# A change to a kernel

A Trainium2 kernel in Tile. Each change is traced through the code before it is run; then its result is given, and at the end why.

## The inputs

From the reference program:

~~~python
D_MODEL = 1024
BATCH = 1
SEQ = 512
DEPTH = 1
NSA_HEADS = 8
NSA_KV_GROUPS = 2
NSA_HEAD_DIM = 64
NSA_WIDTH = NSA_HEADS * NSA_HEAD_DIM
NSA_KV_WIDTH = NSA_KV_GROUPS * NSA_HEAD_DIM
CMP_LEN = 32
CMP_STRIDE = 16
CMP_HIDDEN = 256
SEL_BLOCK = 64
SEL_TOPN = 16
WINDOW = 512
Q_BLOCK = 128
ROPE_THETA = 500000.0
ROPE_DIM = NSA_HEAD_DIM // 4
RET_HEADS = 4
RET_QK_DIM = 128
RET_V_DIM = 256
RET_QK_WIDTH = RET_HEADS * RET_QK_DIM
RET_V_WIDTH = RET_HEADS * RET_V_DIM
RET_CHUNK = 128
RET_ROPE_BASE = 10000.0
RMS_EPS = 1e-6
GN_EPS = 1e-6
PROJ_SIZES = (
    NSA_WIDTH,
    NSA_KV_WIDTH,
    NSA_KV_WIDTH,
    NSA_KV_WIDTH,
    NSA_KV_WIDTH,
    NSA_KV_WIDTH,
    NSA_KV_WIDTH,
    NSA_HEADS * 3,
    NSA_WIDTH,
    RET_QK_WIDTH,
    RET_QK_WIDTH,
    RET_V_WIDTH,
    RET_V_WIDTH,
    D_MODEL,
    D_MODEL,
)
PROJ_TOTAL = sum(PROJ_SIZES)
kernel_name = "hybrid_nsa_retention_gated_block"
_drawn_inputs = setup_inputs
def setup_inputs(seed: int = 0) -> dict:
    key = jax.random.key(seed)
    ks = jax.random.split(key, 16)
    f32 = jnp.float32
    nrm = lambda k, shape, fan_in: jax.random.normal(k, shape, f32) * (fan_in ** -0.5)
    cmp_in = CMP_LEN * NSA_HEAD_DIM
    return {
        "x": jax.random.normal(ks[0], (BATCH, SEQ, D_MODEL), f32),
        "norm_pre": 1.0 + 0.05 * jax.random.normal(ks[1], (D_MODEL,), f32),
        "w_in": nrm(ks[2], (D_MODEL, PROJ_TOTAL), D_MODEL),
        "b_nsa_gate": 0.1 * jax.random.normal(ks[3], (NSA_HEADS * 3,), f32),
        "cmp_pe_k": 0.02 * jax.random.normal(ks[4], (CMP_LEN, NSA_HEAD_DIM), f32),
        "cmp_w1_k": nrm(ks[5], (cmp_in, CMP_HIDDEN), cmp_in),
        "cmp_w2_k": nrm(ks[6], (CMP_HIDDEN, NSA_HEAD_DIM), CMP_HIDDEN),
        "cmp_pe_v": 0.02 * jax.random.normal(ks[7], (CMP_LEN, NSA_HEAD_DIM), f32),
        "cmp_w1_v": nrm(ks[8], (cmp_in, CMP_HIDDEN), cmp_in),
        "cmp_w2_v": nrm(ks[9], (CMP_HIDDEN, NSA_HEAD_DIM), CMP_HIDDEN),
        "w_nsa_o": nrm(ks[10], (NSA_WIDTH, D_MODEL), NSA_WIDTH),
        "w_ret_o": nrm(ks[11], (RET_V_WIDTH, D_MODEL), RET_V_WIDTH),
        "w_out": nrm(ks[12], (D_MODEL, D_MODEL), D_MODEL),
        "norm_post": 1.0 + 0.05 * jax.random.normal(ks[13], (D_MODEL,), f32),
    }
def setup_inputs(seed=0):
    import zlib
    import numpy as np
    out = dict(_drawn_inputs(seed))
    spreads = {}
    factors = {'b_nsa_gate': 8.0, 'cmp_pe_k': 64.0, 'cmp_pe_v': 8.0}
    for name, (base, spread) in spreads.items():
        noise = np.random.default_rng([zlib.crc32(name.encode()), seed]).standard_normal(out[name].shape)
        drawn = base * np.exp(spread * noise) if base else spread * noise
        out[name] = __import__('jax').numpy.asarray(drawn.astype(out[name].dtype))
    for name, factor in factors.items():
        out[name] = (out[name] * factor).astype(out[name].dtype)
    return out
~~~

## The kernel

This version passes the check below. Parts that the changes do not touch are left out, as marked.

~~~python
from contextlib import ExitStack
import numpy as np
import concourse.bass as bass
import concourse.tile as tile
from concourse import mybir
from concourse._compat import with_exitstack
from concourse.masks import make_identity
FT = mybir.dt.float32
FR = mybir.dt.float32r
BF = mybir.dt.bfloat16
AF = mybir.ActivationFunctionType
OP = mybir.AluOpType
AX = mybir.AxisListType
PSUM = bass.MemoryType.PSUM
P = 128
SEQ, D = 512, 1024
NT = SEQ // P
KD = D // P
NEG = -3.0e38
GH = [1.0 - 2.0 ** (-5.0 - h) for h in range(4)]
C_Q, C_A, C_C, C_Z = 0, 512, 1024, 1304
C_QR, C_KR, C_VR, C_ZR, C_MA, C_MB = 1816, 2328, 2840, 3864, 4888, 5912
NR, NW = 4, 9
PLAN = (("Z", 0), ("MA", 0), ("ZR", 0), ("QK", 0), ("VR", 0), ("PAIR", 1), ("VR", 1),
        ("MB", 0), ("NO", 0), ("RO", 0), ("MA", 1), ("NO", 1), ("MB", 1), ("RO", 1))
SEVEN = (("MA", 1), ("MB", 1))
MAIN = 9
LAG, PE_LAG = 55.0, 60.0
TAIL = {"act": 110.0, "dve": 82.0, "pool": 45.0}
MARGIN = 50.0
MARGINS = {"tail_m": 250.0, "tail_qk": 250.0, "att_cmp": 0.0, "att_head": 100.0, "tail_q": 0.0, "tail_zr": 0.0, "split_lo": 100.0, "zr_end": 150.0, "tail_z": 400.0, "splitter": 250.0, "qk_end": 250.0, "ret": 20.0, "x_split": 400.0}
SOON = 2
PSOON = 3
ISSUE = 8.0
SLACK = 700.0
WAKE = 7
SIGN, SIGN_LAG = 4, 22000.0
HOLD_C = 1200.0
EARLY = 1300.0
HOLD = 800.0
OSUMS = (1, 0, 0, 0, 1, 0, 0, 0)
FIRST, NEXT, BESIDE = 6, 19, 4000.0
DVE_BIAS = 500
class Order:
    def __init__(self):
        self.now = 0.0
        self.eng = {"act": 0.0, "dve": 0.0, "pool": 0.0, "dma": 0.0}
        self.ring = 500.0
        self.flying = [0.0] * 8
        self.moving = 0.0
        self.port = 0.0
        self.after = 0.0
        self.cos, self.n = [], 0
        self.flags = set()
    def spawn(self, gen, prio):
        self.cos.append([prio, self.n, 0.0, gen])
        self.n += 1
    def need(self, *names):
        return lambda: all(n in self.flags for n in names)
    def pe(self, cost, r=0.0, after=0.0):
        cost += 0.0 if after else self.after
        self.after = after
        self.now = max(self.now, r + LAG) + cost
        return self.now + 170.0
    def begin(self, e, r=0.0, port=False):
        return max(self.eng[e], r + LAG, self.port if port else 0.0)
    def op(self, e, cost, r=0.0, port=False):
        self.eng[e] = self.begin(e, r, port) + cost + ISSUE
        if port:
            self.port = self.eng[e]
        return self.eng[e] + TAIL[e]
    def dma(self, nbytes, r=0.0, n=1):
        for _ in range(n):
            self.ring = max(self.ring, r + LAG, self.flying.pop(0) + LAG) + 475
            self.beside = self.ring < self.moving
            self.eng["dma"] = max(self.eng["dma"], self.ring + 625) + nbytes / n / (190.0 if self.beside else 380.0)
            self.flying.append(self.eng["dma"] + 910 + BESIDE * self.beside)
        return self.flying[-1]
    def sums(self, e, ns):
        self.moving = max(self.moving, e) + ns
    def run(self):
        while self.cos:
            best = None
            for c in sorted(self.cos, key=lambda c: (c[0]() if callable(c[0]) else c[0], c[1])):
                w, e = c[2] if isinstance(c[2], tuple) else (c[2], None)
                if callable(w):
                    if not w():
                        continue
                    w = 0.0
# ... lines 90 to 92 left out
                if w <= self.now:
                    best = c
                    break
                if best is None or w < best_w:
                    best, best_w = c, w
            assert best is not None, f"nothing can be issued {[c[3].__name__ for c in self.cos]} {sorted(self.flags)}"
            if isinstance(best[2], tuple):
                self.now = max(self.now, best[2][0] + LAG, self.eng[best[2][1]] - SLACK)
            elif not callable(best[2]):
                self.now = max(self.now, best[2] + LAG)
            try:
                best[2] = next(best[3])
                if best[2] is None:
                    best[2] = 0.0
            except StopIteration:
                self.cos.remove(best)
class Ring:
    def __init__(self, items, lag=0.0):
        self.free, self.lag = [(0.0, x) for x in items], lag
    def get(self):
        while not self.free:
            yield lambda: bool(self.free)
        r, x = self.free.pop(0)
        yield r + self.lag
        return x
    def put(self, x, r=0.0):
        self.free.append((r, x))
@with_exitstack
def block_kernel(ctx: ExitStack, tc, x, xT, x0s, ws, small, w2s, norm_post, rope_r, dmask, out):
    nc = tc.nc
    V, S, G, T, DMA = nc.vector, nc.scalar, nc.gpsimd, nc.tensor, nc.sync
    sp = ctx.enter_context(tc.tile_pool(name="small", bufs=1))
    cp = ctx.enter_context(tc.tile_pool(name="const", bufs=1))
    wp = ctx.enter_context(tc.tile_pool(name="wts", bufs=1))
    hp_ = ctx.enter_context(tc.tile_pool(name="hT", bufs=1))
    bp = ctx.enter_context(tc.tile_pool(name="big", bufs=1))
    rp = ctx.enter_context(tc.tile_pool(name="raw", bufs=1))
    dp = ctx.enter_context(tc.tile_pool(name="sums", bufs=1, space=bass.MemoryType.DRAM))
    ep = ctx.enter_context(tc.tile_pool(name="end", bufs=1))
    pp = ctx.enter_context(tc.tile_pool(name="ps", bufs=1, space=PSUM))
    ctx.enter_context(tc.manual_schedule())
    arena_l = bp.tile([P, 28 * 256], FT, name="arena_l", tag="low")
    arena_f = bp.tile([P, 14 * 256], FT, name="arena_f")
    arena_r = bp.tile([P, 70 * 256], FR, name="arena_r")
    def at(kb, n, dt=FT):
        o = int(kb * 256)
        if dt == FR:
            return arena_r[:, o:o + n]
        assert o >= 28 * 256 or o + n <= 28 * 256
        return arena_f[:, o - 28 * 256:o - 28 * 256 + n] if o >= 28 * 256 else arena_l[:, o:o + n]
    def f(ap):
        return ap.bitcast(FT)
    banks = [pp.tile([P, 512], FT, name=f"bank{i}") for i in range(8)]
    ACC, PS, PT, PO = (Ring(b, PE_LAG) for b in (banks[0:2], banks[2:4], banks[4:6], banks[6:8]))
    od = Order()
    def size(a):
        n = 1
        for k in a.shape[1:]:
            n *= k
        return n
    def far(a):
        return a.space == PSUM
    def near(*aps):
        return not any(far(a) for a in aps)
    def part(a, ns):
        return ns if far(a) and a.shape[0] < P else 0
    def act_ns(o, i, k=0):
        return 0.833 * size(o) + (51 + part(i, 110) if far(i) else 93) + 93 * k
    def copy_ns(o, i, k=0):
        return (1.042 if far(i) else 0.521) * size(o) + 69 + 61 * k + part(i, 93)
    def lazy(*vals):
        return sum(v is not None and not isinstance(v, (int, float)) for v in vals)
    def act(o, i, func=AF.Copy, r=0.0, **kw):
        S.activation(o, i, func, **kw)
        return od.op("act", act_ns(o, i, lazy(kw.get("bias"), kw.get("scale"))) + (95 if "accum_out" in kw else 0), r)
    def cp_any(o, i, r=0.0):
        cd = copy_ns(o, i)
        if od.begin("act", r) + act_ns(o, i) <= od.begin("dve", r, near(i)) + cd + DVE_BIAS:
            return act(o, i, r=r)
        V.tensor_copy(o, i)
        return od.op("dve", cd, r, near(i))
    def tt(o, a, b, op, r=0.0, e="dve"):
        (V if e == "dve" else G).tensor_tensor(o, a, b, op=op)
        if op == OP.pow:
            return od.op(e, 300 + 164 * size(o), r, True)
        return od.op(e, (1.042 * size(o) + 69 + max(part(a, 93), part(b, 93))) if e == "dve" else (2.36 * size(o) + 77), r, e == "pool" or near(o, a, b))
    def ts(o, a, s1, s2, op0, op1=None, r=0.0):
        if op1 is None:
            V.tensor_scalar(o, a, s1, None, op0=op0)
        else:
            V.tensor_scalar(o, a, s1, s2, op0=op0, op1=op1)
        return od.op("dve", copy_ns(o, a, lazy(s1, s2)), r, near(o, a))
    def stt(o, a, s, b, op0, op1, r=0.0):
        V.scalar_tensor_tensor(o, a, s, b, op0=op0, op1=op1)
        return od.op("dve", 1.042 * size(o) + 69 + 61 * lazy(s) + max(part(a, 93), part(b, 93)), r, near(o, a, b))
    def recip(o, a, r=0.0):
        V.reciprocal(o, a)
        return od.op("dve", 8.3 * size(o) + 66, r)
    def mm(ps, a, b, start, stop, r=0.0, cost=None):
        T.matmul(ps, a, b, start=start, stop=stop)
        return od.pe(cost or (0.4418 * size(b) + 2 if size(b) > 64 else 112 if a.shape[-1] > 64 else 54), r)
    def tr(ps, a, idn, r=0.0):
        T.transpose(ps, a, idn)
        return od.pe(86 if a.dtype == FR else 108, r, 45.0 if a.dtype == FR else 31.0)
    def mm3(ps, ah, al, bh, bl, first, last, r=0.0):
        mm(ps, ah, bh, first, False, r)
        mm(ps, ah, bl, False, False)
        return mm(ps, al, bh, False, last)
    def sub_split(lo, src, hi, r, e="dve"):
        return tt(lo, src, f(hi), OP.subtract, r, e)
    rsrow = bp.tile([P, SEQ], FT, name="rsrow")
    V.memset(rsrow[:, 0:P], 0.0)
    ident = cp.tile([P, P], FT, name="ident")
    make_identity(nc, ident)
    identr = cp.tile([P, P], FR, name="identr")
    V.tensor_copy(identr, ident)
    sg0 = bp.tile([P, 2048], FT, name="sg")
    identp = sg0[:, 512:640]
    V.tensor_copy(identp.rearrange("p (l c) -> p l c", l=16), ident.rearrange("p (c l) -> p l c", l=16))
    nhalf = cp.tile([P, 4], FT, name="nhalf")
    G.memset(nhalf, -0.5)
    hTh = hp_.tile([P, KD, SEQ], FR, name="hTh")
    hTl = hp_.tile([P, KD, SEQ], FR, name="hTl")
    qT = [at(4 * t, 1024, FR).rearrange("p (h c) -> p h c", h=8) for t in range(NT)]
    kA = at(16, 2048, FR).rearrange("p (b g c) -> p b g c", b=2, g=2)
    kB = at(24, 2048, FR).rearrange("p (b g c) -> p b g c", b=2, g=2)
    VS = at(32, 2048, FR).rearrange("p (t b g s c) -> p t b g s c", t=NT, b=2, g=2, s=2)
    Xs = [at(44 + 8 * i, 2048, FR).rearrange("p (l s c) -> p l s c", l=16, s=2) for i in range(2)]
    PHL = Ring([at(o, 1024, FR) for o in (60, 64, 40)])
    pcz = at(68, 512, FR)
    PC = Ring([pcz[0:96]])
# ... lines 224 to 228 left out
    VR = [Ring([(at(o, 512, FR), at(o + 2, 512, FR)) for o in os]) for os in ((12, 8), ())]
    Rh, Rl = at(40, 512, FR), at(42, 512, FR)
    AHL = Ring([(at(60 + 2 * i, 256, FR), at(61 + 2 * i, 256, FR)) for i in range(2)])
    KNHL = Ring([(at(64 + 2 * i, 256, FR), at(65 + 2 * i, 256, FR)) for i in range(2)])
    gah = at(44, 2048, FR).rearrange("p (j c) -> p j c", j=4)
    gal = at(52, 2048, FR).rearrange("p (j c) -> p j c", j=4)
    MO_H = [at((32 if i < 4 else 36) + 2 * i, 512, FR) for i in range(8)]
    MO_L = [at((60 if i < 4 else 44) + 2 * i, 512, FR) for i in range(8)]
    xTf = [at(2 * k, SEQ) for k in range(KD)]
    xt = [at(o, D) for o in (16, 20, 32, 24)]
    szn = at(0, 2048).rearrange("p (j c) -> p j c", j=4)
    Xk = at(24, 1024).rearrange("p (l g c) -> p l g c", l=16, g=2)
    Xv = at(28, 1024).rearrange("p (l g c) -> p l g c", l=16, g=2)
    KD6 = Ring([at(32 + 3 * i, 768) for i in range(2)])
    KD2 = Ring([at(16 + i, 256) for i in range(2)])
    NAT = Ring([bp.tile([P, 512], FT, name=f"nat{i}") for i in range(4)])
    PR = Ring([at(8 + 2 * i, 512) for i in range(8)])
    SMC = Ring([(at(27, 256).rearrange("p (h c) -> p h c", h=8), at(24, 256).rearrange("p (h c) -> p h c", h=8))])
    rtab = at(28, 512)
    zt = [[at((8 if hp else 30) + 2 * t, 512) for t in range(NT)] for hp in range(2)]
    kf = [at(38 + t, 256) for t in range(NT)]
    GB = Ring([at(16 + 2 * i, 512) for i in range(2)])
    AM = Ring([at(24 + i, 256) for i in range(2)])
    Rf = at(26, 512)
    sgw = [sg0, at(30, 2048)]
    sgs = [sgw[i // 4][:, i % 4 * 512:(i % 4 + 1) * 512] for i in range(8)]
    G1 = []
    SH, low = [], [arena_l]
    def sum_tiles():
        low[0] = t = bp.tile([P, 28 * 256], FR, name="sums", tag="low")
        v = [t[:, i * 1024:(i + 1) * 1024] for i in range(7)] + [at(40, 1024, FR)]
        v = [a.rearrange("p (k c) -> p k c", k=4) for a in v]
        SH.extend(zip(v[0::2], v[1::2]))
    XR, OT = [], []
    loads, off = [], 0
    osums, psums, issued = [], [], [0]
    s02, s1, s3, s21 = (dp.tile([P, n + 16], FT, name=f"s{i}")[:, 0:n] for i, n in enumerate((2048, 1024, 1024, 1024)))
    stab = [s02[:, 0:1024], s1, s02[:, 1024:2048], s3]
    two = lambda a: a.rearrange("p (j n) -> p j n", j=2)
    hsums = [(two(s02), s21.unsqueeze(1).broadcast_to([P, 2, 1024])), (s1, stab[0]), (s3, s1)]
    sload, svoff = {}, []
    tsv = [dp.tile([P, 2064], FT, name=f"t{i}")[:, 0:2048] for i in range(4)]
    mark = sp.tile([P, 1], FT, name="mark")
    for pieces in stream_shape():
        if pieces == "seven":
            b11, b12, b21, b22 = (ws[off + i * P * 1024:off + (i + 1) * P * 1024].rearrange("(p n) -> p n", p=P)
                                  for i in range(4))
            t1, t2, t3, t4 = (t[:, len(svoff) * 1024:(len(svoff) + 1) * 1024] for t in tsv)
            if not svoff:
                for w in (11, 12, 10, 13):
                    sload[len(loads)] = w
                    loads.append((stab[w - 10], [1024]))
            svoff.append(off)
            loads.extend((a, [1024]) for a in (b11, b21, t2, t3, t1, t4, b22))
            off += 4 * P * 1024
            continue
        if pieces in ("pair", "out"):
            b11, b12, b21, b22 = (ws[off + 2 * q * P * 1024:off + (2 * q + 2) * P * 1024]
                                  .rearrange("(j p n) -> p j n", j=2, p=P) for q in range(4))
            t1, t2, t3, t4 = (two(dp.tile([P, 2064], FT, name=f"{pieces}{i}")[:, 0:2048]) for i in range(4))
            (osums if pieces == "out" else psums).extend(
                ((t1, b11), (t3, b12), (t2, b11), (t4, b21), (t1, b12), (t3, b22), (t2, t3), (t4, t2)))
            for n, q in enumerate((b11, t3, t2, t4, t1, b21, b22)):
                if pieces == "pair" and n in (1, 2, 4, 6):
                    sload[len(loads)] = w = {1: 2, 2: 1, 4: 0, 6: 3}[n]
                    loads.append((stab[w], [1024]))
                loads.extend((q[:, j, :], [1024]) for j in range(2))
            off += 8 * P * 1024
            continue
# ... lines 298 to 302 left out
    t1, t2, t3, t4 = map(two, tsv)
    sums = ((t1, b11), (t3, b12), (t2, b11), (t4, b21), (t1, b12), (t3, b22), (t2, t3), (t4, t2))
    seq = [(o, a, i >= 4) for s in (psums, sums, osums) for i, (o, a) in enumerate(s)]
    for i, h in zip((4, 7, 9), hsums):
        seq[i:i] = [(*h, True)]
    def add_sums(n):
        for _ in range(n):
            o, a, add = seq[issued[0]]
            if add:
                G.dma_start(o, a, accum_op=OP.add)
            else:
                G.dma_start(o, a)
            od.sums(od.op("pool", 1000.0), 6000.0 if add else 3500.0)
            issued[0] += 1
    def weight_sums():
        yield od.need("hq")
        G.tensor_copy(mark, last[0])
        od.op("pool", 70.0, last[1])
        add_sums(FIRST)
        yield od.need("hq", "Z0")
        G.tensor_copy(mark, szn[:, 0, 0:1])
        od.op("pool", 70.0, zready[0])
        add_sums(NEXT)
    raws, parts, done = [], [], []
    WC = [tuple(at(44, 4480, FR)[:, (2 * p + i) * 280:(2 * p + i + 1) * 280] for i in range(2)) for p in range(KD)]
    def in_ring(p):
        return min(p, KD) + max(p - 2 * KD, 0) - sum(min(max(p - 2 * i, 0), 2) for i in sload)
    hook = {}
    def load_next():
        i = len(raws)
        if i < len(loads):
            raw = rp.tile([P, 1024], FT, name="raw", tag="raw", bufs=NR)
# ... lines 335 to 348 left out
    SB = {w: (at(o, 1024, FR), at(o + 4, 1024, FR)) for w, o in ((2, 24), (1, 8), (0, 24), (3, 8))}
    sfree = {}
    def used_up(r):
        done.append(r)
    nxt = [0]
    def splitter():
        for i, (_, pieces) in enumerate(loads):
            n = sum(pieces)
            for k in range(2):
# ... lines 358 to 379 left out
                else:
                    hi = wp.tile([P, 512], FR, name="whi", tag="whi", bufs=NW)
                    lo = wp.tile([P, 512], FR, name="wlo", tag="wlo", bufs=NW)
# ... lines 383 to 393 left out
    def split_lo(p, hi, lo, src, vh, vl, r):
        yield lambda: rank(p)() == 0 or od.eng["dve"] <= od.now + SLACK
        yield r
        if sload.get(p // 2, 0) % 10 == 1:
            r = stt(vl, src, -1.0, f(vh), OP.mult, OP.subtract, r)
        else:
            r = sub_split(vl, src, vh, r)
        yield lambda: len(parts) == p
        parts.append((hi, lo, r))
        if p % 2 and len(raws) <= p // 2 + NR:
            load_next()
    used, wanted = [0], [0]
    def rank(p):
        return lambda: 0 if p <= wanted[0] + (PSOON if p in pairp else SOON) else 4
    pairp = range(2 * min(sload) - 4, 2 * sorted(sload)[3] + 6)
    class Block:
        def __init__(self, nk, n):
            self.base, self.nk, self.n = used[0], nk, n
            used[0] += nk
        def views(self, kt):
            hi, lo, r = parts[self.base + kt]
            return hi[:, :self.n], lo[:, :self.n], r
        def ready(self, kt):
            i = self.base + kt
            wanted[0] = max(wanted[0], i)
            return parts[i][2] + PE_LAG if i < len(parts) else (lambda: i < len(parts))
    def nat(blk, t, n, last, lh=None, ll=None, c0=0, wait=None):
        ps = yield from ACC.get()
        lh = lh or (lambda kt: hTh[:, kt, t * P:(t + 1) * P])
        ll = ll or (lambda kt: hTl[:, kt, t * P:(t + 1) * P])
        for kt in range(blk.nk):
            if wait:
# ... lines 426 to 434 left out
    def tra(blk, j, last, mh, ml):
        ps = yield from ACC.get()
        for kt in range(blk.nk):
            yield blk.ready(kt)
            wh, wl, r = blk.views(kt)
            c = slice(j * P, (j + 1) * P)
            mm(ps, wh[:, c], mh(kt), kt == 0, False, r)
            mm(ps, wh[:, c], ml(kt), False, False)
            e = mm(ps, wl[:, c], mh(kt), False, kt == blk.nk - 1)
            if last:
                used_up(e)
        return ps, e
    hT_of = (lambda kt: hTh[:, kt, :]), (lambda kt: hTl[:, kt, :])
    x0 = sg0[:, 0:KD + 256]
    gpk = cp.tile([P, KD], FT, name="gpk")
    gp = x0[:, 0:KD]
    cst = cp.tile([P, NT * 32 + 24 + 32], FT, name="cst")
    ss = cp.tile([P, NT], FT, name="ss")
    rs3 = cp.tile([P, 3, NT], FT, name="rs3")
    xTr, hready = [0.0] * KD, [0.0] * KD
    xr_, rsr, rwr = {}, [0.0], [0.0]
    def load_xT(k):
        c0 = 0 if k else 256
        DMA.dma_start(xTf[k][:, c0:], xT[k * P:(k + 1) * P, c0:])
        xTr[k] = od.dma(P * (SEQ - c0) * 4)
    def load_x(t):
        DMA.dma_start(xt[t], x[t * P:(t + 1) * P, :])
        xr_[t] = od.dma(P * D * 4)
    def h_split():
        for k in range(KD):
            yield lambda: xTr[k] > 0
            for c, v in h_parts(k):
                yield xTr[k], "act"
                e = act(hTh[:, k, c], v, r=xTr[k], scale=gp[:, k:k + 1])
            od.spawn(h_low(k, e), 0)
    def h_parts(k):
        return ((slice(0, 256), x0[:, KD:KD + 256]), (slice(256, 512), xTf[0][:, 256:512])) if k == 0 else ((slice(0, 512), xTf[k]),)
    def h_low(k, e):
        for c, v in h_parts(k):
            yield e, "dve"
            hready[k] = stt(hTl[:, k, c], v, gp[:, k:k + 1], f(hTh[:, k, c]), OP.mult, OP.subtract, e)
        od.flags.add(f"h{k}")
        od.spawn(signed(k, hready[k]), SIGN)
    def signed(k, e):
        if k == 0:
            ts(ngp, gp, -1.0, None, OP.mult)
        yield e + SIGN_LAG, "act"
        v = [x0[:, KD:KD + 256] if k == 0 else xTf[k][:, 0:256], xTf[k][:, 256:512]]
        o = [xTf[k][:, i * 256:(i + 1) * 256] for i in range(2)]
        for i in range(2):
# ... lines 485 to 487 left out
        for t, i in ((stab[2], 1), (stab[1], 1), (s21, 0)) if k < 4 else ((stab[0], 0), (stab[3], 1)):
            DMA.dma_start(t[:, c], o[i])
            od.dma(P * 1024, e)
        signs[0] += 1
        if signs[0] == KD:
            last.extend((o[1][:, 0:1], e))
            od.flags.add("hq")
    ngp = cp.tile([P, KD], FT, name="ngp")
    signs, last = [0], []
    def norms():
# ... lines 498 to 509 left out
        ps = yield from PT.get()
        for t in range(NT):
            e = tr(ps[:, t * P:(t + 1) * P], rs3[:, 0, t:t + 1].broadcast_to([P, P]), ident, rsr[0])
        yield e, "act"
        rwr[0] = act(rsrow, ps, r=e)
        PT.put(ps, rwr[0])
        od.flags.add("rsrow")
    def rs(t, i=0):
        return rs3[:, i, t:t + 1]
    maskp = cp.tile([P, 512], FT, name="maskp")
    cmask = cp.tile([P, NT, 32], FT, name="cmask")
    ropen = cst[:, 0:NT * 32].rearrange("p (t c) -> p t c", t=NT)
    bg = cst[:, NT * 32:NT * 32 + 24]
    gate = cp.tile([P, NT, 24], FT, name="gate")
    kc = cp.tile([P, 2, 2, 32], FR, name="kc")
    vcs = cp.tile([96, 2, 2, 64], FR, name="vcs")
    pes = [cst[:, NT * 32 + 24 + 16 * i:NT * 32 + 40 + 16 * i] for i in range(2)]
    w2 = [at(38 + i, 256).rearrange("p (k r c) -> p k r c", k=2, r=2) for i in range(2)]
    dm = at(20, 512).rearrange("p (h c) -> p h c", h=4)
    def dup(a, n=2):
        return a.unsqueeze(1).broadcast_to([P, n, a.shape[-1]])
    def rope16(v, t, shape, r, e="dve"):
        n = int(np.prod(shape))
        pat = {1: "p (a c) -> p a c", 2: "p (a b c) -> p a b c"}[len(shape)]
        kw = dict(zip("ab", shape))
        t1, t2 = (at(41 + 0.5 * i, n * 16).rearrange(pat, **kw) for i in range(2))
        def bc(a):
            c = a.shape[-1]
            for _ in shape:
                a = a.unsqueeze(1)
            return a.broadcast_to([P, *shape, c])
# ... lines 541 to 546 left out
    def doubled(kn, a, b, kd, r):
        n = (b - a) // 64
        V.tensor_copy(kd.rearrange("p (a r c) -> p a r c", a=n, r=2),
                      kn[:, a:b].rearrange("p (a c) -> p a c", c=64).unsqueeze(2).broadcast_to([P, n, 2, 64]))
        return od.op("dve", 0.53 * n * P + 70, r, True)
    def keysT(kd, off, br, t, r):
        ps = yield from PT.get()
        yield r + PE_LAG
        for g in range(2):
            e = tr(ps[:, g * P:(g + 1) * P], kd[:, off + g * P:off + (g + 1) * P], ident, r)
        yield e, "act"
        v = ps[:, 0:256].rearrange("p (g c) -> p g c", g=2)
# ... lines 559 to 564 left out
    def vals(src, br, t, r):
        for g in range(2):
            sv = src[:, g * 64:(g + 1) * 64]
            e = act(VS[:, t, br, g, g, :], sv, r=r)
            e = sub_split(VS[:, t, br, g, 1 - g, :], sv, VS[:, t, br, g, g, :], e)
        return e
    def tail_a(t, ps, e, ring):
        yield od.need("const", "rs")
        kn = yield from NAT.get()
        yield max(e, constr["rope"], rsr[0]), "act"
        e = act(kn, ps, r=e, scale=rs(t))
# ... lines 576 to 581 left out
        ev = vals(kn[:, 384:512], 0, t, 0.0)
        NAT.put(kn, ev)
        yield e + HOLD
        yield from keysT(kd, 512, 0, t, e)
# ... lines 586 to 632 left out
    def gates():
        yield od.need("C0", "C1", "C2", "C3")
        e = act(gate, gate, AF.Tanh, scale=0.5)
        yield e, "dve"
        ts(gate, gate, 0.25, 0.25, OP.mult, OP.add, e)
        od.flags.add("gate")
    def x_split(i):
        X, xs = (Xk, Xv)[i], Xs[i]
        yield od.need("A0", "A1", "A2", "A3", "edges")
        v = X.rearrange("p l g c -> p l (g c)")
        e = act(xs[:, :, 0, :], v)
        yield e, "dve"
        xr[i] = sub_split(xs[:, :, 1, :], v, xs[:, :, 0, :], e)
        od.flags.add(f"xs{i}")
        if "xs0" in od.flags and "xs1" in od.flags:
            load_rtab(0, max(xr))
# ... lines 649 to 746 left out
    def av(t, g, st, mv, r):
        a = avs[t, g]
        e = mm(a["po"], st, mv, a["n"] == 0, a["n"] == a["total"] - 1, r)
        a["n"] += 1
        a["e"] = e
        return e
    def att_cmp(t):
# ... lines 754 to 765 left out
        mx = sp.tile([P, 8], FT, name="mx", tag="mx", bufs=2)
# ... lines 767 to 773 left out
        zc = sp.tile([P, 8], FT, name="zc", tag="zc", bufs=2)
# ... lines 775 to 845 left out
    def attention():
        for t in reversed(range(NT)):
# ... lines 848 to 854 left out
            for g in range(2):
                for brs in ([(0, 1)] if t <= 1 else [(0,), (1,)]):
                    slots = []
                    stat = sp.tile([P, 3, 4 * len(brs)], FT, name=f"stat{len(brs)}", tag=f"stat{len(brs)}", bufs=3)
# ... lines 859 to 885 left out
    def att_out():
        for t, g in ((t, g) for t in reversed(range(NT)) for g in range(2)):
            yield lambda: (t, g) in avs
            a = avs[t, g]
            po = yield from PO.get()
            a["po"] = po
            od.spawn(att_sum(t, g, po), 1)
# ... lines 893 to 897 left out
        low = yield from NAT.get()
# ... lines 899 to 916 left out
    ATT = tuple(f"att{t}{g}" for t in range(NT) for g in range(2))
# ... lines 918 to 922 left out
        sg = yield from NAT.get()
# ... lines 924 to 933 left out
    def load_rtab(i, r):
        rtr[0] = od.dma(P * 2048, r)
        DMA.dma_start(rtab, rope_r[i // 4, i % 4 * P:(i % 4 + 1) * P, :])
    def tail_qk(hp, t, ps, e, ring=ACC):
# ... lines 938 to 975 left out
    def pair():
        blk = Block(36, 512)
        X, Q = [(yield from ACC.get())], []
        U, Z = (maskp, at(22, 512)), zt[1]
        p1, p7, u1, fr, n_at = [], [], [], {}, (0, 6, 12, 16, 22, 26, 32)
        def quarter(i, j):
            def of(s, m):
                c = slice((1 - i) * 256 + m * P, (1 - i) * 256 + (m + 1) * P)
                return hTh[:, 4 * j + s, c], hTl[:, 4 * j + s, c]
            return of
        def summed(w):
            def of(s, m):
                c = slice(s * 256 + m * P, s * 256 + (m + 1) * P)
                return SB[w][0][:, c], SB[w][1][:, c]
            return of
        def kept(ps, dst, lst, e):
            yield od.need(*ATT)
            yield e, "act"
            lst.append(act(dst, ps, r=e))
        def joined(ps, src, lst, m, e, key, dst):
            yield lambda: len(lst) == 2
            yield max(e, lst[m]), "dve"
            fr[key, m] = e = tt(dst, ps, src, OP.add, max(e, lst[m]))
            return e
        def qk_end(t, ps, src, lst, m, e, key):
            if key == 5:
                yield od.need(f"qkv1{m}")
                e = max(e, qkv[m])
            e = yield from joined(ps, src, lst, m, e, key, U[m])
            if key == 5:
                PS.put(ps, e)
            od.spawn(tail_qk(1, t, U[m], e, None), 1)
# ... lines 1008 to 1029 left out
        for n, (ps, of, so) in enumerate(plan):
# ... lines 1031 to 1083 left out
    def ret(hp, t, ps, e):
# ... lines 1085 to 1165 left out
        mv = sp.tile([P, 2, 2], FT, name="mv", tag="mv", bufs=2)
        rv = sp.tile([P, 2], FT, name="rv", tag="rv", bufs=2)
        for a in range(2):
            st = sp.tile([P, 6], FT, name="st", tag="st", bufs=4)
# ... lines 1170 to 1188 left out
        for a in range(4):
            e = tr(pt[:, a * P:(a + 1) * P], gb[:, a * P:(a + 1) * P], ident)
        GB.put(gb, e)
        yield e, "act"
# ... lines 1193 to 1215 left out
    RETA = tuple(f"ret{hp}{t}" for hp in range(2) for t in range(NT))
    def tail_m(half, i, ps, e):
        if half == 0 and i >= 4:
            yield od.need(f"ret0{i - 4}")
        if half == 1:
            yield od.need(*[f"mg{k}" for k in range(4)])
        yield e, "dve"
        e = tt(sgs[i], ps, rsrow, OP.mult, e)
        ACC.put(ps, e)
        yield e, "act"
        e = act(sgs[i], sgs[i], AF.Tanh, r=e, scale=0.5)
        sgr[i] = e
        od.flags.add(f"sg{half}{i}")
    sgr = [0.0] * 8
    def end_loads():
        t = bp.tile([P, 28 * 256], FT, name="ends", tag="low")
        v = [t[:, o * 256:o * 256 + D] for o in range(0, 28, 4)]
        OT.extend(v[0:4])
        XR.extend([at(30, D), at(34, D), *v[4:7]])
        DMA.dma_start(XR[4], norm_post.rearrange("(o n) -> o n", o=1).broadcast_to([P, D]))
        for t in range(2, 4):
            DMA.dma_start(XR[t], x[t * P:(t + 1) * P, :])
            od.dma(P * 4096)
    def h_sums():
        yield od.need("ga", *RETA)
        sum_tiles()
        for w, i in ((11, 0), (12, 1), (10, 2), (13, 3)):
            SB[w] = tuple(a.rearrange("p k c -> p (k c)") for a in SH[i])
            sfree[w] = max(gar[0], gbr[0])
        od.flags.add("sums")
    sblk = []
    def product(blk, n, mh, ml, wait):
        ps = yield from ACC.get()
# ... lines 1249 to 1264 left out
    def seven(name, half):
        if not sblk:
            sblk.append(Block(8, 512))
            for _ in range(8):
# ... lines 1269 to 1275 left out
        for n, (m, summed) in enumerate(ops):
            mh, ml = SH[m] if summed else m
            ps, e = yield from product(blk, n, mh, ml, summed)
            od.spawn(seven_end(st, n, ps, e), 1)
    def seven_end(st, n, ps, e):
        yield lambda: st.get("done", 0) == n
        v = ps.rearrange("p (m c) -> p m c", m=2)
        if n == 0:
            st["u"] = yield from NAT.get()
            yield e, "act"
            st["ur"] = act(st["u"], ps, r=e)
# ... lines 1287 to 1290 left out
        if n == 3:
            st["w"] = yield from NAT.get()
        yield max(e, st["ur"], st.get("wr", 0.0)), "dve"
        u, w = st["u"], st.get("w")
        uv = u.rearrange("p (m c) -> p m c", m=2)
        r = max(e, st["ur"])
        def gate_of(i, j, b, r):
            c = slice((1 - i) * 256, (2 - i) * 256)
            bv = b.rearrange("p (m c) -> p m c", m=2)
            if st["off"]:
                sg = [(sgw[1].rearrange("p (f c) -> p f c", f=4)[:, 2 * j:2 * j + 2, c], v, bv)]
            elif j:
                sg = [(at(38, 1024).rearrange("p (f c) -> p f c", f=2)[:, :, c], v, bv)]
            else:
                sg = [(G1[m][:, c].unsqueeze(1), v[:, m:m + 1, :], bv[:, m:m + 1, :]) for m in range(2)]
            for g, a, b in sg:
                r = tt(g, a, b, OP.add, r)
            return [g for g, _, _ in sg], r
        sg = None
# ... lines 1310 to 1350 left out
    def ga_split():
        es = []
        for j in range(4):
            yield od.need(f"qkend{j // 2}", *ATT)
            yield qend[j // 2], "act"
            es.append(act(gah[:, j, :], szn[:, j, :], r=qend[j // 2]))
        for j in range(4):
            yield od.need(f"qkend{2 + j // 2}")
            yield max(es[j], qend[2 + j // 2]), "dve"
            gar[0] = sub_split(gal[:, j, :], szn[:, j, :], gah[:, j, :], max(es[j], qend[2 + j // 2]))
        od.flags.add("ga")
    gar = [0.0]
    def tail_ya(half, ft, ps, e):
        yield od.need(f"sg{half}{ft}")
        yield max(e, sgr[ft]), "dve"
        a = (sgs, G1)[half][ft]
        e = stt(a, a, 1.0, ps, OP.add, OP.mult, e)
        ACC.put(ps, e)
        od.flags.add(f"ya{half}{ft}")
    def tail_yb(half, ft, ps, e):
        yield od.need(f"ya{half}{ft}", f"sg{half}{4 + ft}")
        yield max(e, sgr[4 + ft]), "dve"
        e = stt(sgs[4 + ft], sgs[4 + ft], 1.0, ps, OP.add, OP.mult, e)
        ACC.put(ps, e)
        a = (sgs, G1)[half][ft]
        e = tt(a, a, sgs[4 + ft], OP.add, e)
        if half:
# ... lines 1378 to 1382 left out
    RS = Ring([rsrow[:, 0:256], rsrow[:, 256:512]])
    sor = [[0.0] * 4 for _ in range(2)]
    def mo_split(k, a, n, r):
        e = act(MO_H[k][:, 0:n], a[:, 0:n], r=r)
        yield e, "dve"
        e = sub_split(MO_L[k][:, 0:n], a[:, 0:n], MO_H[k][:, 0:n], e)
        od.flags.add(f"mg{k}")
        return e
    def s_split(i, c, a, r):
        e = act(hTh[:, i, c], a, r=r)
        yield e, "dve"
        return sub_split(hTl[:, i, c], a, hTh[:, i, c], e)
    def s_early(s):
        yield od.need("end00", "end01", "end10", "end11")
        t = yield from RS.get()
        yield 0.0, "dve"
        e = tt(t, sgs[s][:, 0:256], sgs[s][:, 256:512], OP.subtract)
        yield e, "act"
        sor[0][s] = yield from s_split(2 * s + 1, slice(0, 256), t, e)
        RS.put(t, sor[0][s])
        od.flags.add(f"se{s}")
    def s_late(s, r):
        yield r, "dve"
        m0, m1, t = sgs[s], G1[s], sgs[4 + s]
        e = tt(t[:, 0:256], m1[:, 256:512], m0[:, 256:512], OP.subtract, r)
        e = stt(t[:, 256:512], t[:, 0:256], -1.0, m0[:, 0:256], OP.mult, OP.subtract, e)
# ... lines 1409 to 1417 left out
        yield e, "act"
        s4r[s] = e = yield from s_split(2 * s + 1, slice(256, 512), m0[:, 256:512], e)
        od.flags.add(f"s4{s}")
        if all(f"s4{i}" in od.flags for i in range(4)):
            for t in range(2):
                DMA.dma_start(at(30 + 4 * t, D), x[t * P:(t + 1) * P, :])
                od.dma(P * 4096, max(s4r))
    s4r = [0.0] * 4
    mor = [0.0] * 8
    G1.extend([maskp, at(28, 512), at(38, 512), at(40, 512)])
    ss2 = cp.tile([P, NT, 2], FT, name="ss2")
    p1, p7 = [], []
    def keep(ps, lst, e, dst=None):
        if dst is None:
            dst = yield from NAT.get()
        else:
            yield od.need("s42", "s43")
        yield e, "act"
        e = act(dst, ps, r=e)
        lst.append((dst, e))
    def tail_o(t, i, ps, e, plus=None):
# ... lines 1439 to 1452 left out
        if i:
            e = ts(ss2[:, t, 1:2], ss2[:, t, 1:2], ss2[:, t, 0:1], 4e-6, OP.add, OP.add, ea)
            r2 = sp.tile([P, 1], FT, name="rr", tag="rr", bufs=4)
            er = tt(r2, ss2[:, t, 1:2], nhalf[:, 0:1], OP.pow, e, "pool")
            od.flags.add(f"pow{t}")
        tt(o, src, XR[4][:, hc], OP.mult, ea)
        if not i:
            return
        yield er, "dve"
# ... lines 1462 to 1465 left out
        for a, b in ((0, 512), (512, D)) if t != 1 else ((0, 384), (384, 768), (768, D)):
            e = stt(OT[t][:, a:b], OT[t][:, a:b], r2, XR[t][:, a:b], OP.mult, OP.add, er)
            DMA.dma_start(out[t * P:(t + 1) * P, a:b], OT[t][:, a:b])
    free = {}
    def out_seven():
        blk = Block(28, 512)
        X = [(yield from PS.get()), (yield from PS.get())]
        Q = [(yield from PS.get()), (yield from PS.get())]
        Y, u1 = [], []
        def quarter(i, j):
            def of(s, m):
                c = slice(i * 256 + m * P, i * 256 + (m + 1) * P)
                return MO_H[4 * j + s][:, c], MO_L[4 * j + s][:, c]
            return of, lambda s: (f"mg{4 * j + s}", mor, 4 * j + s)
        def summed(w):
            def of(s, m):
                c = slice(w % 2 * 256 + m * P, w % 2 * 256 + (m + 1) * P)
                return hTh[:, 2 * s + w // 2, c], hTl[:, 2 * s + w // 2, c]
            return of, lambda s: (f"sl{s}", sor[1], s) if w < 2 else (f"se{s}", sor[0], s) if w == 2 else (f"s4{s}", s4r, s)
# ... lines 1485 to 1487 left out
        for n, (ps, (of, src)) in enumerate(plan):
# ... lines 1489 to 1518 left out
            for m in range(2):
# ... lines 1520 to 1525 left out
                elif n == 2:
                    od.spawn(keep(ps[m], u1, e, G1[2 + m]), 1)
                elif n == 3:
                    od.spawn(tail_o(2 + m, 0, ps[m], e, (u1, m)), 1)
# ... lines 1530 to 1533 left out
    def flip():
        yield 0.0, "act"
        act(XR[4][:, 512:D], XR[4][:, 512:D], scale=-1.0)
    def masks():
        G.memset(maskp, 0.0)
        G.affine_select(out=maskp[:, 384:512], in_=maskp[:, 384:512], compare_op=OP.is_ge, fill=-NEG, base=0,
                        pattern=[[-1, P]], channel_multiplier=1)
        G.memset(cmask, 0.0)
        G.affine_select(out=cmask, in_=cmask, compare_op=OP.is_ge, fill=NEG, base=-31,
                        pattern=[[P, NT], [-16, 32]], channel_multiplier=1)
        for g in range(2):
            G.tensor_copy(vcs[:, g, 1 - g, :], maskp[0:96, 0:64])
            G.tensor_copy(vcs[64:96, g, g, :], maskp[64:96, 0:64])
            G.tensor_copy(pcz[64:96, g * 256:(g + 1) * 256], maskp[64:96, 0:256])
    def edges():
        yield od.need("rs")
        yield rsr[0] + 200.0
        for X in (Xk, Xv):
            G.memset(X[64:128, :, :, 31:32], 0.0)
            od.op("pool", 65)
        G.tensor_copy(gpk, gp)
        od.op("pool", 80)
        od.flags.add("edges")
    def const_loads():
        DMA.dma_start(cst, small)
        constr["rope"] = od.dma(P * 736)
        DMA.dma_start(at(38, 512), w2s)
        od.dma(P * 2048)
        od.flags.add("const")
    constr = {}
    def main():
        blk = Block(8, 512)
        acc = []
        for ring in (PS, PS, PO, PO):
            acc.append((ring, (yield from ring.get())))
        for k in range(KD):
            yield lambda: xTr[k] > 0
            yield xTr[k] + 1000.0
# ... lines 1572 to 1574 left out
            for i, (lh, w) in enumerate(((hTh, wh), (hTl, wh), (hTh, wl))):
                for t in range(NT):
                    if i == 1 and t == 0:
                        yield od.need(f"h{k}")
                        yield hready[k] + PE_LAG
                    e = mm(acc[t][1], lh[:, k, t * P:(t + 1) * P], w, k + i == 0, k + i == KD + 1, r)
                    if k == KD - 1 and i == 2:
                        od.spawn(tail_a(t, acc[t][1], e, acc[t][0]), 1)
                yield
            used_up(e)
        blk = Block(8, 280)
        for t in range(NT):
            ps, e = yield from nat(blk, t, 280, t == NT - 1)
            od.spawn(tail_c(t, ps, e), 1)
        for i in range(2):
# ... lines 1590 to 1593 left out
        for t in reversed(range(NT)):
            ps, e = yield from nat(blk, t, 512, t == 0)
            od.spawn(tail_q(t, ps, e), 1)
        for i in range(2):
# ... lines 1598 to 1638 left out
    for _ in range(WAKE):
# ... lines 1640 to 1674 left out
def stream_shape():
    yield [512, 512]
    yield from [[1024]] * 3
    yield from [[560]] * 4
    yield from [[1024]] * (4 + 8)
    for b in PLAN:
        yield from ["seven"] if b in SEVEN else ["pair"] if b[0] == "PAIR" else [[1024]] * (2 if b[0] == "NO" else 4)
    yield "out"
# ... lines 1683 to 1686 left out
    def quarters(w):
        return [a for r in range(2) for c in range(2) for a in pair(w[r * 512:(r + 1) * 512, c * 512:(c + 1) * 512])]
# ... lines 1689 to 1715 left out
def kernel(**inputs):
# ... lines 1717 to 1720 left out
    def add(name, a):
        a = np.ascontiguousarray(a)
        arrays[f"in_{name}_dram"] = a
        args.append(nc.dram_tensor(f"in_{name}_dram", a.shape, mybir.dt.from_np(a.dtype), kind="ExternalInput").ap())
# ... lines 1725 to 1731 left out
    add("small", np.concatenate([rope_n.reshape(NT, P, 32).transpose(1, 0, 2).reshape(P, NT * 32),
                                 np.tile(np.asarray(inputs["b_nsa_gate"]).reshape(1, 24), (P, 1)), *pes], axis=1))
    w2 = [np.asarray(inputs[f"cmp_w2_{n}"]).reshape(2, P, 64).transpose(1, 0, 2) for n in "kv"]
# ... lines 1735 to 1738 left out
    args.append(nc.dram_tensor("out_0_dram", (SEQ, D), FT, kind="ExternalOutput").ap())
# ... lines 1740 to 1744 left out
~~~

## The check

Each version is built for the chip and then run in the instruction-level simulator with its race detector on. The run must end, and the outputs must be finite and agree with the reference within bounds. A version can fail by a data race, a semaphore race, a deadlock, NaN or inf, wrong values, a read of memory that it has not written, or a refusal by the build. The simulator fills memory that was never written with NaN and refuses most reads of bytes that still belong to an earlier tile. Tile gives a tile its slot at its first write; tiles of one tag take their slots in the order in which the code first writes them, while other ready work may be reordered; a deadlock over slots is found when the kernel is built.

## Change 1, to the kernel above

~~~diff
--- before.py
+++ after.py
@@ -121,6 +121,17 @@
 def block_kernel(ctx: ExitStack, tc, x, xT, x0s, ws, small, w2s, norm_post, rope_r, dmask, out):
     nc = tc.nc
     V, S, G, T, DMA = nc.vector, nc.scalar, nc.gpsimd, nc.tensor, nc.sync
+    nc.alloc_sbuf_tensor("room", [P, 58 * 256], FT)
+    low, made = nc.sbuf_base - 58 * 1024, {}
+    def words(kb, n, dt=FT):
+        key = int(kb * 1024), n, dt
+        if key not in made:
+            made[key] = nc.alloc_sbuf_tensor_at(f"{'words' if dt == FT else 'shorts'}{key[0]}_{n}", [P, n], dt,
+                                                offset=low + key[0])
+        return made[key].ap()
+    def short(a):
+        kb, n = next(k[:2] for k, t in made.items() if t.name == a.tensor.name)
+        return bass.AP(tensor=words(kb / 1024, n, FR).tensor, offset=a.offset, ap=a.ap)
     sp = ctx.enter_context(tc.tile_pool(name="small", bufs=1))
     cp = ctx.enter_context(tc.tile_pool(name="const", bufs=1))
     wp = ctx.enter_context(tc.tile_pool(name="wts", bufs=1))
@@ -131,15 +142,13 @@
     ep = ctx.enter_context(tc.tile_pool(name="end", bufs=1))
     pp = ctx.enter_context(tc.tile_pool(name="ps", bufs=1, space=PSUM))
     ctx.enter_context(tc.manual_schedule())
-    arena_l = bp.tile([P, 28 * 256], FT, name="arena_l", tag="low")
-    arena_f = bp.tile([P, 14 * 256], FT, name="arena_f")
     arena_r = bp.tile([P, 70 * 256], FR, name="arena_r")
     def at(kb, n, dt=FT):
         o = int(kb * 256)
         if dt == FR:
             return arena_r[:, o:o + n]
-        assert o >= 28 * 256 or o + n <= 28 * 256
-        return arena_f[:, o - 28 * 256:o - 28 * 256 + n] if o >= 28 * 256 else arena_l[:, o:o + n]
+        assert o + n <= 42 * 256
+        return words(kb, n)
     def f(ap):
         return ap.bitcast(FT)
     banks = [pp.tile([P, 512], FT, name=f"bank{i}") for i in range(8)]
@@ -192,6 +201,8 @@
         T.matmul(ps, a, b, start=start, stop=stop)
         return od.pe(cost or (0.4418 * size(b) + 2 if size(b) > 64 else 112 if a.shape[-1] > 64 else 54), r)
     def tr(ps, a, idn, r=0.0):
+        if a.tensor.name.startswith("words"):
+            ps, a, idn = ps.bitcast(FR), short(a), identr if idn is ident else identp
         T.transpose(ps, a, idn)
         return od.pe(86 if a.dtype == FR else 108, r, 45.0 if a.dtype == FR else 31.0)
     def mm3(ps, ah, al, bh, bl, first, last, r=0.0):
@@ -206,8 +217,8 @@
     make_identity(nc, ident)
     identr = cp.tile([P, P], FR, name="identr")
     V.tensor_copy(identr, ident)
-    sg0 = bp.tile([P, 2048], FT, name="sg")
-    identp = sg0[:, 512:640]
+    sg0 = words(50, 2048)
+    identp = words(52, 128, FR)
     V.tensor_copy(identp.rearrange("p (l c) -> p l c", l=16), ident.rearrange("p (c l) -> p l c", l=16))
     nhalf = cp.tile([P, 4], FT, name="nhalf")
     G.memset(nhalf, -0.5)
@@ -241,7 +252,7 @@
     Xv = at(28, 1024).rearrange("p (l g c) -> p l g c", l=16, g=2)
     KD6 = Ring([at(32 + 3 * i, 768) for i in range(2)])
     KD2 = Ring([at(16 + i, 256) for i in range(2)])
-    NAT = Ring([bp.tile([P, 512], FT, name=f"nat{i}") for i in range(4)])
+    NAT = Ring([words(42 + 2 * i, 512) for i in range(4)])
     PR = Ring([at(8 + 2 * i, 512) for i in range(8)])
     SMC = Ring([(at(27, 256).rearrange("p (h c) -> p h c", h=8), at(24, 256).rearrange("p (h c) -> p h c", h=8))])
     rtab = at(28, 512)
@@ -253,10 +264,9 @@
     sgw = [sg0, at(30, 2048)]
     sgs = [sgw[i // 4][:, i % 4 * 512:(i % 4 + 1) * 512] for i in range(8)]
     G1 = []
-    SH, low = [], [arena_l]
+    SH = []
     def sum_tiles():
-        low[0] = t = bp.tile([P, 28 * 256], FR, name="sums", tag="low")
-        v = [t[:, i * 1024:(i + 1) * 1024] for i in range(7)] + [at(40, 1024, FR)]
+        v = [words(4 * i, 1024, FR) for i in range(7)] + [at(40, 1024, FR)]
         v = [a.rearrange("p (k c) -> p k c", k=4) for a in v]
         SH.extend(zip(v[0::2], v[1::2]))
     XR, OT = [], []
@@ -445,7 +455,7 @@
                 used_up(e)
         return ps, e
     hT_of = (lambda kt: hTh[:, kt, :]), (lambda kt: hTl[:, kt, :])
-    x0 = sg0[:, 0:KD + 256]
+    x0 = words(50, KD + 256)
     gpk = cp.tile([P, KD], FT, name="gpk")
     gp = x0[:, 0:KD]
     cst = cp.tile([P, NT * 32 + 24 + 32], FT, name="cst")
@@ -524,7 +534,8 @@
     kc = cp.tile([P, 2, 2, 32], FR, name="kc")
     vcs = cp.tile([96, 2, 2, 64], FR, name="vcs")
     pes = [cst[:, NT * 32 + 24 + 16 * i:NT * 32 + 40 + 16 * i] for i in range(2)]
-    w2 = [at(38 + i, 256).rearrange("p (k r c) -> p k r c", k=2, r=2) for i in range(2)]
+    w2s_ = at(38, 512)
+    w2 = [w2s_[:, i * 256:(i + 1) * 256].rearrange("p (k r c) -> p k r c", k=2, r=2) for i in range(2)]
     dm = at(20, 512).rearrange("p (h c) -> p h c", h=4)
     def dup(a, n=2):
         return a.unsqueeze(1).broadcast_to([P, n, a.shape[-1]])
@@ -1228,8 +1239,7 @@
         od.flags.add(f"sg{half}{i}")
     sgr = [0.0] * 8
     def end_loads():
-        t = bp.tile([P, 28 * 256], FT, name="ends", tag="low")
-        v = [t[:, o * 256:o * 256 + D] for o in range(0, 28, 4)]
+        v = [at(o, D) for o in range(0, 28, 4)]
         OT.extend(v[0:4])
         XR.extend([at(30, D), at(34, D), *v[4:7]])
         DMA.dma_start(XR[4], norm_post.rearrange("(o n) -> o n", o=1).broadcast_to([P, D]))
@@ -1424,7 +1434,7 @@
                 od.dma(P * 4096, max(s4r))
     s4r = [0.0] * 4
     mor = [0.0] * 8
-    G1.extend([maskp, at(28, 512), at(38, 512), at(40, 512)])
+    G1.extend([maskp, at(28, 512), *(at(38, 1024)[:, i * 512:(i + 1) * 512] for i in range(2))])
     ss2 = cp.tile([P, NT, 2], FT, name="ss2")
     p1, p7 = [], []
     def keep(ps, lst, e, dst=None):
@@ -1557,7 +1567,7 @@
     def const_loads():
         DMA.dma_start(cst, small)
         constr["rope"] = od.dma(P * 736)
-        DMA.dma_start(at(38, 512), w2s)
+        DMA.dma_start(w2s_, w2s)
         od.dma(P * 2048)
         od.flags.add("const")
     constr = {}
~~~

### Trace

1. The hunks, in the diff's order.
- Hunk 1: reserves "room", [128, 58·256] fp32, outside the pools. `words(kb, n, dt)` makes one raw SBUF tensor per key (byte offset, n, dtype) at `low + key[0]`. `short(a)` gives the same access pattern on an FR tensor over the same bytes.
- Hunk 2: removes the tiles `arena_l` (tag "low") and `arena_f`; fp32 `at` returns `words(kb, n)`.
- Hunk 3: `tr` turns a transpose of a "words" tensor into an FR transpose: `ps.bitcast(FR)`, `short(a)`, `identr` or `identp`.
- Hunk 4: `sg0` becomes words 50–58 KiB; `identp` becomes FR at 52–52.5 KiB.
- Hunk 5: the four `NAT` tiles become words 42–50 KiB.
- Hunk 6: `sum_tiles` takes FR tensors over 0–28 KiB, with no tag "low".
- Hunk 7: `x0` becomes its own tensor, 264 words at 50 KiB.
- Hunk 8: `w2` becomes slices of `w2s_ = at(38, 512)`.
- Hunk 9: `end_loads` takes fp32 words over 0–28 KiB.
- Hunk 10: `G1[2]`, `G1[3]` become slices of `at(38, 1024)`.
- Hunk 11: the `w2s` load writes `w2s_`.

2. Space. Removed: 28 (tag "low") + 14 + 8 (`sg`) + 4·2 (`nat`) = 58 KiB. Added: 58·256·4 = 59392 bytes = 58 KiB. The total is unchanged. Layout: 0–42 `at`, 42–50 `NAT`, 50–58 `sg0`. `words(50, 2048)` ends at byte 51200 + 8192 = 59392, the end of the room. The highest printed fp32 `at` uses are `at(41.5, n*16)`, `at(38, 1024)` and `kf[3] = at(41, 256)`; the last two end at 42 KiB, and the assert bounds the rest.

3. `short`. `key[0]` is in bytes and `kb / 1024` goes back through `int(kb * 1024)`. For 42496 (41.5 KiB) the division is exact, so the key is the same. FR and FT are both 4 bytes and the shape is [P, n], so `a.offset` and `a.ap` address identical bytes. The generator in `next(...)` has yielded before `words` inserts into `made`. All offsets are multiples of 512 bytes, so element alignment holds.

4. Which transposes change? `keysT`: `tr(ps[...], kd[...], ident, r)` with `kd` from `KD6` (words32768_768, words35840_768) or `KD2`. `ret`: `tr(pt[...], gb[...], ident)` with `gb` from `GB` (words16384_512, words18432_512). `norms` transposes `rs3`, a pool tile, and stays as it was. Further transposes sit in `tail_a`, `compress`, `att_*`, `tail_q` and `tail_qk`, whose lines are left out.

5. Is the operand legal? Output, data and identity are all FR, and the output is a PSUM bank with a 4-byte dtype. The Trainium skill, "PSUM — Partial Sum Buffer", states that transposes write the input dtype uncast, which matches the bitcast. The data was written as fp32 by `doubled` (`V.tensor_copy(kd...)`), so it was never cast to FR by an engine, whereas `identr` and `identp` are cast by `V.tensor_copy`. Could the builder refuse an FR operand with an fp32 writer? The FR name shorts32768_768 has no writer at all, so a check by name finds no fp32 writer to object to. The Trainium skill does not say whether such a check exists. The point stays open as a risk of refusal.

6. Who writes those bytes under the name read? No instruction writes shorts32768_768. Trip t = 0 of `tail_a`: `doubled` on VectorE writes words32768_768, then `keysT(kd, 512, 0, t, e)` reads words 512–640 (g = 0) and 640–768 (g = 1) under the shorts name on TensorE. The `yield r + PE_LAG` and the `od` times only choose issue order; they emit no semaphore. The Trainium skill, "Trainium Architecture — The Big Picture", says engines synchronize only through semaphores. So the order rests on the scheduler seeing two fixed-address tensors overlap in bytes. If it goes by name, this read races on the first `keysT`; if by address, it is ordered. No printed line settles which.

7. Evidence in the diff about names. Hunks 8, 10 and 11 make writer and reader share one tensor object. `w2` was `at(38, 256)`, `at(39, 256)` under a load to `at(38, 512)`; it is now sliced from the loaded tensor. `G1[2..3]` now slice words38912_1024, the key that `gate_of` uses in `at(38, 1024)`. So for plain fp32 data the writer's name and the reader's name agree in these places, and the read is ordered either way.

8. Remaining overlaps under different names. `xTf[0..3]` (0–8 KiB) against `szn = at(0, 2048)`; `xt[0]` (16–20) against `PR[4..5]`, `KD2`, `GB`; `rtab` against `Xv`; `x0` and `identp` against `sg0`; `zt[0]` against `sgw[1]`. These are reuses, write after read. Before, each group lay in one tile and was ordered by its history. Now, for example, `tail_m(0, 1)` writes `sgs[1]` = 52–54 KiB over `identp` while the last transpose reading `identp` is under another name. A tracker going by address orders all of them; one going by name leaves some covered only by chains through PSUM rings.

9. Waits that go with the tag "low". Before, the first write of "sums" waited for every access of `arena_l`, and "ends" waited for every access of "sums". `h_sums` yields on `od.need("ga", *RETA)`, so all readers of `szn`, `zt[1]`, `GB`, `AM`, `Rf` are issued before `SH` is written. The `end_loads` DMAs write `XR[4]` = 16–20 KiB, `XR[2]` = 8–12, `XR[3]` = 12–16? Recount: `XR = [at(30), at(34), v[4], v[5], v[6]]`, so `XR[2]` = 16–20, `XR[3]` = 20–24, `XR[4]` = 24–28 KiB. These DMAs overwrite `SH[2]` and the first of `SH[3]`, which TensorE reads in `product`. The place where `end_loads` is called is left out. A byte-level dependency orders them once they are issued after those matmuls, as the earlier tag order required.

10. Stale reads. `s_late` and `tail_yb` read `G1[1] = at(28, 512)`, the same key as `rtab`; its writer is `gate_of` through `G1[m]`, the same object. `tail_o` reads `XR[0] = at(30, D)`, written by `DMA.dma_start(at(30 + 4 * t, D), ...)`, the same cached key (30720, 1024, FT); t = 1 gives (34816, 1024, FT) = `XR[1]`. Both close. `gp` is read from `x0` by `h_split`, `h_low`, `signed` and `edges`, all before `sg0` is written at `tail_m`.

11. Values. A transpose in FR may shorten the data if the array rounds FR inputs; the kernel's hi/lo splits suggest FR carries fewer bits when cast. `keysT` splits its result into hi and lo afterwards, so a loss would make the low parts of keys and of `gb` vanish. The Trainium skill does not say whether an FR transpose rounds. The cost line `86 if a.dtype == FR else 108` shows only that the cost model has a price for FR transposes. A loss here would be of reduced-precision size, not gross.

12. Weighing. No printed line makes a fault certain. The possible ones, in the order met: a refusal of the FR operand without a casting writer (step 5), a race on the first `keysT` read under the shorts name (step 6), reuse races at 0–28 KiB (step 9), and lost low bits (step 11). The riskiest access is `T.transpose(ps, a, idn)` on `short(a)`; it names exactly the writer's bytes through `offset=low + key[0]`, which orders it under byte-level tracking. Space, indices and issue order all hold. The forecast is a pass, with a data race the likeliest alternative.

Verdict before the run: it passes the check (chance of passing: 57 in 100).

### Result

The version passed the check.

## Why change 1 passed

A near version read memory that it had not written, or went out of bounds:

~~~text
RuntimeError: Attempt to read data for sbuf tensor words38912_512_176 (id: 68) accessed memory that's potentially conflicting with
  - words38912_1024_4324 (line 129, id: 543)
~~~

From that version to this one:

~~~diff
--- before.py
+++ after.py
@@ -1435,5 +1435,5 @@
     s4r = [0.0] * 4
     mor = [0.0] * 8
-    G1.extend([maskp, at(28, 512), at(38, 512), at(40, 512)])
+    G1.extend([maskp, at(28, 512), *(at(38, 1024)[:, i * 512:(i + 1) * 512] for i in range(2))])
     ss2 = cp.tile([P, NT, 2], FT, name="ss2")
     p1, p7 = [], []
~~~

The change turns tiles into raw tensors that alias by address, one per `words` key. The message shows a read refused because bytes that it reads still belong to another tensor, here one of a different length at the same offset. In the transposes a different name was not refused: the passing version reads their data through `short(a)`, under a name that nothing writes. This comes from the check, the message and the pass, not from a skill page.

The weakest place is 38–42 KiB. `gate_of` writes through `at(38, 1024)` (bytes 38912–43008), and `tail_ya` then reads `(sgs, G1)[half][ft]`. In the near version `G1[2] = at(38, 512)` was a separate tensor. The message names exactly this pair: a read of `words38912_512` conflicting with `words38912_1024`. It names no instruction, so the reader is likely `tail_ya` with half 1, ft 2.

The line `*(at(38, 1024)[:, i * 512:(i + 1) * 512] for i in range(2))` slices the cached tensor that `gate_of` writes, so the names agree. In the original kernel both views were slices of the one tile `arena_f`. The bytes are the same under either name, so the near fault is likely a refusal by the simulator alone; its effect on a chip is not run.

The FR transposes through `short(a)` were built, raised no race or refused read, and gave values within bounds in the simulator. FR rounding on a chip is not run.

The trace in hindsight. The forecast was right. Step 7 decided it: `G1[2..3]` slice the key that `gate_of` uses. It argued ordering, while the near run shows the refused read was the danger.

Step 9's first figures, `XR[4]` = 16–20, `XR[2]` = 8–12 and `XR[3]` = 12–16, were false and corrected there to 24–28, 16–20 and 20–24 KiB. Step 10's "its writer is `gate_of` through `G1[m]`" rests on left-out `seven_end` lines, and "all before `sg0` is written" rests on the left-out lines that spawn the work. Step 9 rested on the unprinted call of `end_loads`, and steps 6 and 8 on a guess about tracking by address.

The pass settles the doubts of steps 5, 6, 8, 9 and 11 for the build and the simulator only; no second fault showed.

To carry over. When slices of one tile become separate fixed-address tensors keyed by offset, length and dtype, check for every read that its writer uses the same key; here the transposes through `short(a)` passed without that. A wider write read back through a narrower tensor at the same offset was refused here.
